# Modulation column blocks computed beside the first projection of layer 0: choice of engine, tile tables and schedule

A Trainium2 kernel in Tile, reviewed for correctness before it was run.

## The reference

~~~python
import jax, jax.numpy as jnp
from jax import lax
import numpy as np
D_MODEL = 2048
BATCH = 1
SEQ = 256
DEPTH = 2
CTX_LEN = 256
GRID_W = 64
CHUNK = 128
EPS = 1e-6
A_HEADS = 4
A_DIM = 128
A_WIDTH = A_HEADS * A_DIM
B_HEADS = 8
B_KV_HEADS = 2
HEAD_DIM = 128
B_GROUP = B_HEADS // B_KV_HEADS
B_WIDTH = B_HEADS * HEAD_DIM
B_KV_WIDTH = B_KV_HEADS * HEAD_DIM
WINDOW = 128
ROPE_THETA = 10000.0
ROPE_FREQS = HEAD_DIM // 4
C_GROUPS = 4
C_DIM = 128
C_WIDTH = C_GROUPS * C_DIM
MIX_WIDTH = A_WIDTH + B_WIDTH + C_WIDTH
SPLIT_SIZES = (A_WIDTH, A_WIDTH, A_WIDTH, B_WIDTH, B_KV_WIDTH, B_KV_WIDTH, B_WIDTH, C_WIDTH, C_WIDTH)
IN_COLS = 3 * A_WIDTH + 2 * B_WIDTH + 2 * B_KV_WIDTH + 2 * C_WIDTH
NEG_INF = -1e30
kernel_name = "hybrid_gmlp_swa_fnet_diffusion_trunk"
def rmsnorm(x, g):
    xf = x.astype(jnp.float32)
    y = xf * lax.rsqrt(jnp.mean(xf * xf, axis=-1, keepdims=True) + EPS)
    return (y * g.astype(jnp.float32)).astype(x.dtype)
def split_cols(proj):
    idx, acc = [], 0
    for s in SPLIT_SIZES[:-1]:
        acc += s
        idx.append(acc)
    return jnp.split(proj, idx, axis=-1)
def rope_tables(row, col):
    freqs = ROPE_THETA ** (-jnp.arange(ROPE_FREQS, dtype=jnp.float32) / ROPE_FREQS)
    ang = jnp.stack([row.astype(jnp.float32)[:, None] * freqs,
                     col.astype(jnp.float32)[:, None] * freqs], axis=1)
    ang = jnp.broadcast_to(ang[:, :, None, :], (ang.shape[0], 2, 2, ROPE_FREQS))
    ang = ang.reshape(ang.shape[0], HEAD_DIM)
    return jnp.cos(ang), jnp.sin(ang)
def rope_2d(x, cos, sin):
    shp = x.shape
    xf = x.astype(jnp.float32).reshape(*shp[:-1], 2, 2, ROPE_FREQS)
    rot = jnp.stack([-xf[..., 1, :], xf[..., 0, :]], axis=-2).reshape(shp)
    out = xf.reshape(shp) * cos[None, :, None, :] + rot * sin[None, :, None, :]
    return out.astype(x.dtype)
def chunk_gmlp(u, v, g_sgu, w_s, b_s):
    bsz, t, _ = v.shape
    nc = t // CHUNK
    vn = rmsnorm(v, g_sgu).reshape(bsz, nc, CHUNK, A_HEADS, A_DIM)
    mixed = jnp.einsum('hpq,bcqhd->bcphd', w_s, vn) + b_s.T[None, None, :, :, None]
    return u * mixed.reshape(bsz, t, A_WIDTH)
def fourier_mix(xc, w_f, b_f):
    bsz, t, _ = xc.shape
    xg = xc.reshape(bsz, t, C_GROUPS, C_DIM).astype(jnp.float32)
    y = jnp.fft.fft2(xg, axes=(1, 3), norm='ortho').real.astype(xc.dtype)
    y = jnp.einsum('btgc,gcd->btgd', y, w_f) + b_f
    return y.reshape(bsz, t, C_WIDTH)
def sink_column(sink, shape_prefix):
    s = sink.astype(jnp.float32).reshape(B_KV_HEADS, B_GROUP)
    return jnp.broadcast_to(s[:, :, None, None], shape_prefix + (1,))
def window_attention(q, k, v, k_ctx, v_ctx, sink):
    bsz, s, _, dh = q.shape
    nb = s // CHUNK
    scale = dh ** -0.5
    pad = ((0, 0), (CHUNK, CHUNK), (0, 0), (0, 0))
    kp = jnp.pad(k, pad).reshape(bsz, nb + 2, CHUNK, B_KV_HEADS, dh)
    vp = jnp.pad(v, pad).reshape(bsz, nb + 2, CHUNK, B_KV_HEADS, dh)
    kw = jnp.concatenate([kp[:, :-2], kp[:, 1:-1], kp[:, 2:]], axis=2)
    vw = jnp.concatenate([vp[:, :-2], vp[:, 1:-1], vp[:, 2:]], axis=2)
    qb = q.reshape(bsz, nb, CHUNK, B_KV_HEADS, B_GROUP, dh)
    s_loc = jnp.einsum('bnqkgd,bnjkd->bnkgqj', qb, kw).astype(jnp.float32) * scale
    s_ctx = jnp.einsum('bnqkgd,bmkd->bnkgqm', qb, k_ctx).astype(jnp.float32) * scale
    a = jnp.arange(CHUNK)[:, None]
    j = jnp.arange(3 * CHUNK)[None, :]
    blk = jnp.arange(nb)[:, None, None]
    key_pos = blk * CHUNK - CHUNK + j
    mask = (jnp.abs(j - CHUNK - a) <= WINDOW)[None] & (key_pos >= 0) & (key_pos < s)
    s_loc = jnp.where(mask[None, :, None, None], s_loc, NEG_INF)
    sk = sink_column(sink, (bsz, nb, B_KV_HEADS, B_GROUP, CHUNK))
    n_ctx = k_ctx.shape[1]
    p = jax.nn.softmax(jnp.concatenate([sk, s_ctx, s_loc], axis=-1), axis=-1)
    p_ctx = p[..., 1:1 + n_ctx].astype(v.dtype)
    p_loc = p[..., 1 + n_ctx:].astype(v.dtype)
    o = (jnp.einsum('bnkgqm,bmkd->bnqkgd', p_ctx, v_ctx)
         + jnp.einsum('bnkgqj,bnjkd->bnqkgd', p_loc, vw))
    return o.reshape(bsz, s, B_WIDTH)
def context_attention(q, k, v, sink):
    bsz, n, _, dh = q.shape
    qg = q.reshape(bsz, n, B_KV_HEADS, B_GROUP, dh)
    s = jnp.einsum('blkgd,bmkd->bkglm', qg, k).astype(jnp.float32) * (dh ** -0.5)
    sk = sink_column(sink, (bsz, B_KV_HEADS, B_GROUP, n))
    p = jax.nn.softmax(jnp.concatenate([sk, s], axis=-1), axis=-1)[..., 1:].astype(v.dtype)
    o = jnp.einsum('bkglm,bmkd->blkgd', p, v)
    return o.reshape(bsz, n, B_WIDTH)
def mixer_branches(proj, attn_fn, g_sgu, w_s, b_s, w_f, b_f):
    a_u, a_v, a_g, b_q, b_k, b_v, b_g, c_x, c_g = split_cols(proj)
    y_a = chunk_gmlp(jax.nn.gelu(a_u), jax.nn.gelu(a_v), g_sgu, w_s, b_s) * jax.nn.silu(a_g)
    y_b = attn_fn(b_q, b_k, b_v) * jax.nn.silu(b_g)
    y_c = fourier_mix(c_x, w_f, b_f) * jax.nn.silu(c_g)
    return jnp.concatenate([y_a, y_b, y_c], axis=-1)
def heads(t, n_heads):
    return t.reshape(t.shape[0], t.shape[1], n_heads, HEAD_DIM)
def setup_inputs(seed: int = 0) -> dict:
    key = jax.random.key(seed)
    ks = jax.random.split(key, 20)
    nrm = jax.random.normal
    f32 = jnp.float32
    return {
        "x": nrm(ks[0], (BATCH, SEQ, D_MODEL), f32),
        "c": nrm(ks[1], (BATCH, D_MODEL), f32),
        "ctx": nrm(ks[2], (BATCH, CTX_LEN, D_MODEL), f32),
        "c_ctx": nrm(ks[3], (D_MODEL,), f32),
        "w_mod": nrm(ks[4], (DEPTH, D_MODEL, 3 * D_MODEL), f32) * D_MODEL ** -0.5,
        "b_mod": nrm(ks[5], (DEPTH, 3 * D_MODEL), f32) * 0.01,
        "g_pre": 1.0 + 0.01 * nrm(ks[6], (DEPTH, D_MODEL), f32),
        "g_post": 1.0 + 0.01 * nrm(ks[7], (DEPTH, D_MODEL), f32),
        "w_in": nrm(ks[8], (DEPTH, D_MODEL, IN_COLS), f32) * D_MODEL ** -0.5,
        "w_out": nrm(ks[9], (DEPTH, MIX_WIDTH, D_MODEL), f32) * MIX_WIDTH ** -0.5,
        "g_sgu": 1.0 + 0.01 * nrm(ks[10], (DEPTH, A_WIDTH), f32),
        "w_sgu": nrm(ks[11], (DEPTH, A_HEADS, CHUNK, CHUNK), f32) * CHUNK ** -0.5,
        "b_sgu": nrm(ks[12], (DEPTH, A_HEADS, CHUNK), f32) * 0.01,
        "sink": nrm(ks[13], (DEPTH, B_HEADS), f32) * 0.5,
        "w_fourier": nrm(ks[14], (DEPTH, C_GROUPS, C_DIM, C_DIM), f32) * C_DIM ** -0.5,
        "b_fourier": nrm(ks[15], (DEPTH, C_GROUPS, C_DIM), f32) * 0.01,
    }
def reference(x, c, ctx, c_ctx, w_mod, b_mod, g_pre, g_post, w_in, w_out,
              g_sgu, w_sgu, b_sgu, sink, w_fourier, b_fourier):
    s = x.shape[1]
    rows = s // GRID_W
    row = jnp.repeat(jnp.arange(rows), GRID_W)
    col = jnp.tile(jnp.arange(GRID_W), rows)
    cos, sin = rope_tables(row, col)
    silu_c = jax.nn.silu(c)
    silu_cc = jax.nn.silu(c_ctx)
    for l in range(DEPTH):
        last = l == DEPTH - 1
        shift, scale, gate = jnp.split(silu_c @ w_mod[l] + b_mod[l], 3, axis=-1)
        shift_c, scale_c, gate_c = jnp.split(silu_cc @ w_mod[l] + b_mod[l], 3, axis=-1)
        h = rmsnorm(x, g_pre[l]) * (1.0 + scale[:, None]) + shift[:, None]
        h_c = rmsnorm(ctx, g_pre[l]) * (1.0 + scale_c) + shift_c
        proj = h @ w_in[l]
        proj_c = h_c @ w_in[l]
        pc = split_cols(proj_c)
        k_ctx = heads(pc[4], B_KV_HEADS)
        v_ctx = heads(pc[5], B_KV_HEADS)
        sink_l = sink[l]
        def latent_attn(bq, bk, bv):
            q = rope_2d(heads(bq, B_HEADS), cos, sin)
            k = rope_2d(heads(bk, B_KV_HEADS), cos, sin)
            return window_attention(q, k, heads(bv, B_KV_HEADS), k_ctx, v_ctx, sink_l)
        y = mixer_branches(proj, latent_attn, g_sgu[l], w_sgu[l], b_sgu[l],
                           w_fourier[l], b_fourier[l])
        y = rmsnorm(y @ w_out[l], g_post[l])
        x_new = x + gate[:, None] * y
        if not last:
            def ctx_attn(bq, bk, bv):
                return context_attention(heads(bq, B_HEADS), heads(bk, B_KV_HEADS),
                                         heads(bv, B_KV_HEADS), sink_l)
            y_c = mixer_branches(proj_c, ctx_attn, g_sgu[l], w_sgu[l], b_sgu[l],
                                 w_fourier[l], b_fourier[l])
            y_c = rmsnorm(y_c @ w_out[l], g_post[l])
            ctx = ctx + gate_c * y_c
        x = x_new
    return x
_drawn_inputs = setup_inputs
def setup_inputs(seed=0):
    import zlib
    import numpy as np
    out = dict(_drawn_inputs(seed))
    spreads = {}
    factors = {'b_mod': 3.051,
     'g_pre': 5.301,
     'g_post': 7.411,
     'g_sgu': 8.0,
     'b_sgu': 8.0,
     'sink': 8.0,
     'b_fourier': 8.0}
    for name, (base, spread) in spreads.items():
        noise = np.random.default_rng([zlib.crc32(name.encode()), seed]).standard_normal(out[name].shape)
        drawn = base * np.exp(spread * noise) if base else spread * noise
        out[name] = __import__('jax').numpy.asarray(drawn.astype(out[name].dtype))
    for name, factor in factors.items():
        out[name] = (out[name] * factor).astype(out[name].dtype)
    return out
~~~

## The kernel before

This version passed the check below.

Parts that the change does not touch are left out, as marked.

~~~python
from contextlib import ExitStack
import concourse.bass as bass
import concourse.tile as tile
from concourse import mybir
from concourse._compat import with_exitstack
F32 = mybir.dt.float32
F32R = mybir.dt.float32r
BF16 = mybir.dt.bfloat16
AF = mybir.ActivationFunctionType
ALU = mybir.AluOpType
P = 128
D = 2048
KT = D // P
S = 256
T = 2 * S
EPS = 1e-6
SCALE = 128 ** -0.5
NEG = -1e30
ORDER = [0, 1, 2, 3, 12, 13, 14, 15, 4, 5, 6, 7, 8, 9, 10, 11]
PAIRS, ALONE = [0], list(range(KT))
COL = dict(au=0, av=512, ag=1024, q=1536, k=2560, v=2816, bg=3072, cx=4096, cg=4608)
def units():
# ... lines 23 to 34 left out
UNITS = units()
UIDX = {}
for _i, _u in enumerate(UNITS):
    UIDX.setdefault(_u[0], []).append(_i)
CONST = [("ident", 128), ("sel", 2), ("selq", 32), ("cos", 256), ("sin", 256), ("cc", 128), ("sc", 128),
         ("m0", 128), ("ct", 256), ("nst", 256)]
# ... lines 41 to 44 left out
NCONST = _o
NFIRST = 162
NKEEP = COFF["m0"][0]
VEC = [("bmod", 48), ("gpre", 16), ("gpost", 16), ("gsgu", 4), ("bf", 4)]
# ... lines 49 to 52 left out
NVEC = _o
@with_exitstack
def trunk_kernel(ctx: ExitStack, tc: tile.TileContext, xT, xhalf, cT, wss, wsl, wmod, win, wout0, wout1, const, vec, rows,
                 wmat, bs, sink, out):
    nc = tc.nc
    V, A, G, PE, DMA = nc.vector, nc.scalar, nc.gpsimd, nc.tensor, nc.sync
    pool = ctx.enter_context(tc.tile_pool(name="sb", bufs=1))
    psum = ctx.enter_context(tc.tile_pool(name="ps", bufs=1, space=bass.MemoryType.PSUM))
    W2K = 7
    cnt = [0]
    def sb(shape, dt, tag, bufs=1):
        cnt[0] += 1
        return pool.tile(shape, dt, tag=tag, bufs=bufs, name=f"{tag}_{cnt[0]}")
    def w2k(shape, dt=F32):
        return sb(shape, dt, "w2k", W2K)
    def mm_ps(name="mm"):
        cnt[0] += 1
        return psum.tile([P, 512], F32, tag="mm", bufs=6, name=f"ps_{name}_{cnt[0]}")
    def ms_ps(name="ms"):
        cnt[0] += 1
        return psum.tile([P, 512], F32, tag="ms", bufs=2, name=f"ps_{name}_{cnt[0]}")
# ... lines 74 to 80 left out
    mhalf = mhalf8[:, 0:4]
    V.memset(mhalf, -0.5)
    zero8 = sb([P, 8], F32, "zero8")
    V.memset(zero8, 0.0)
    zero4 = zero8[:, 0:4]
    msx = mhalf8[:, 4:6]
    cs = sb([P, KT, 2], F32, "cs")
    cpad = sb([P, KT, 32], F32, "kt0")
    V.memset(cpad, 0.0)
    unit = sb([P, 4, 2, 16], F32, "red", 2).rearrange("p (u a) b c -> p u (a b c)", u=2)[:, :, 0:32]
    V.memset(unit, 0.0)
    for i in range(2):
        V.memset(unit[:, i, i:i + 1], 1.0)
    class low:
        def __init__(self, n):
            self.n = n
        def __enter__(self):
            self.p = tc.cur_priority
            tc.cur_priority = self.p + self.n
        def __exit__(self, *a):
            tc.cur_priority = self.p
    def cc(name):
        o, w = COFF[name]
        return cst[:, o - P:o - P + w]
    def vc(l, name):
        o, w = VOFF[name]
        return vecs[:, l, o:o + w]
    identr = sb([P, P], F32R, "identr")
    ident = identr.bitcast(F32)
    gs = [sb([P, KT, 2], F32, f"gs{l}") for l in range(2)]
    sh = [sb([P, KT, 2], F32, f"sh{l}") for l in range(2)]
    gg0 = sb([P, KT, 2], F32, "gg0")
    g1 = []
    def mod_cols(l, cb, ps8):
        what, j0 = cb // 4, (cb % 4) * 4
        b = vc(l, "bmod")[:, cb * 4:cb * 4 + 4].unsqueeze(2).to_broadcast([P, 4, 2])
        sl = slice(j0, j0 + 4)
        if what == 0:
            V.tensor_tensor(out=sh[l][:, sl], in0=ps8, in1=b, op=ALU.add)
        else:
            dst = (gs[l] if what == 1 else gg0)[:, sl]
            g = vc(l, "gpre" if what == 1 else "gpost")[:, sl].unsqueeze(2).to_broadcast([P, 4, 2])
            V.scalar_tensor_tensor(out=dst, in0=ps8, scalar=1.0 if what == 1 else 0.0, in1=b,
                                   op0=ALU.add, op1=ALU.add)
            V.tensor_tensor(out=dst, in0=dst, in1=g, op=ALU.mult)
    class Mod:
        N = 2 * P
        def __init__(self, k):
            self.k, self.done, self.ps = k, 0, None
        def load(self):
            k, self.w = self.k, []
            for kg in range(4):
                odd = ("hh14 hl14", "hh15 hl15") if k < 8 else ("yo0 yo1", "yo2 yo3")
                tags = (("mraw", "mraw", "macc", "vv"), ("mg", "mgl") + odd)[k % 2][kg].split()
                step = 4 // len(tags)
                for kk, tag in zip(range(0, 4, step), tags):
                    w = sb([P, step, self.N], F32, tag, 2 if tag == "mraw" else 1)
                    DMA.dma_start(w, wsl[ALONE.index(k), kg][:, kk:kk + step])
                    self.w += [w[:, i] for i in range(step)]
        def rounds(self, n=4):
            if self.ps is None:
                self.ps = ms_ps("mod")
            for kg in range(self.done, self.done + n):
                for kk in range(4):
                    PE.matmul(self.ps[32 * kk:32 * kk + 32, 0:self.N], cpad[:, kg * 4 + kk], self.w[kg * 4 + kk],
                              start=kg == 0, stop=kg == 3, tile_position=(0, 32 * kk))
            self.done += n
        def turn(self):
            self.r = w2k([P, self.N])
            V.transpose(self.r, self.ps[:, 0:self.N])
        def cols(self):
            ps = ms_ps("modc")
            rv = self.r.rearrange("p (j q c) -> p j q c", q=4, c=32)
            for q in range(4):
                PE.matmul(ps[32 * q:32 * q + 32, 0:4], cc("selq"), rv[:, :, q, 0:2], start=True, stop=True,
                          tile_position=(0, 32 * q))
            mod_k(self.k, ps[:, 0:4].rearrange("p (j s) -> p j s", s=2))
    def mod_k(k, v):
        bm = vc(0, "bmod")
        V.scalar_tensor_tensor(out=gs[0][:, k], in0=v[:, 0], scalar=1.0, in1=bm[:, 16 + k:17 + k].to_broadcast([P, 2]),
                               op0=ALU.add, op1=ALU.add)
        V.tensor_tensor(out=gs[0][:, k], in0=gs[0][:, k], in1=vc(0, "gpre")[:, k:k + 1].to_broadcast([P, 2]),
                        op=ALU.mult)
        V.tensor_tensor(out=sh[0][:, k], in0=v[:, 1], in1=bm[:, k:k + 1].to_broadcast([P, 2]), op=ALU.add)
    class Aside(Mod):
        def __init__(self, k, tag, at):
            super().__init__(k)
            self.at, self.w = at, []
            self.acc = sb([P, 2, self.N], F32, tag)
        def load_piece(self):
            i = len(self.w)
            self.w.append(sb([P, 2, self.N], F32, RING[self.at + i]))
            DMA.dma_start(self.w[i], wsl[ALONE.index(self.k), i // 2][:, i % 2 * 2:i % 2 * 2 + 2])
        def step(self, i):
            for kk in range(2 * i, 2 * i + 2 if i < BYDVE[self.k] else 0):
                for s in range(2):
                    if kk == 0:
                        V.tensor_scalar(out=self.acc[:, s], in0=self.w[i][:, kk % 2], scalar1=cs[:, kk, s:s + 1],
                                        scalar2=None, op0=ALU.mult)
                    else:
                        V.scalar_tensor_tensor(out=self.acc[:, s], in0=self.w[i][:, kk % 2], scalar=cs[:, kk, s:s + 1],
                                               in1=self.acc[:, s], op0=ALU.mult, op1=ALU.add)
        def rounds(self, n=4):
            self.done += n
            if self.done == 4:
                self.ps = ms_ps("mod")
                todo = [(cpad[:, kk], self.w[kk // 2][:, kk % 2]) for kk in range(2 * BYDVE[self.k], KT)]
                todo += [(unit[:, s], self.acc[:, s]) for s in range(2)]
                for i, (st, mv) in enumerate(todo):
                    c = slice(32 * (i % 4), 32 * (i % 4) + 32)
                    PE.matmul(self.ps[c, 0:self.N], st, mv, start=i < 4, stop=i >= len(todo) - 4,
                              tile_position=(0, 32 * (i % 4)))
    def mod_dve(l, cb, red):
        acc = sb([P, 2, 512], F32, "macc")
        for kg in range(4):
            for kk in range(4):
                if kk % 2 == 0:
                    w = sb([P, 2, 512], F32, "mraw", 2)
                    DMA.dma_start(w, wmod[(cb - 8) if l == 0 else 4 + cb, kg][:, kk:kk + 2])
                for s in range(2):
                    c = cs[:, kg * 4 + kk, s:s + 1]
                    if kg == 0 and kk == 0:
                        V.tensor_scalar(out=acc[:, s], in0=w[:, kk % 2], scalar1=c, scalar2=None, op0=ALU.mult)
                    else:
                        V.scalar_tensor_tensor(out=acc[:, s], in0=w[:, kk % 2], scalar=c, in1=acc[:, s],
                                               op0=ALU.mult, op1=ALU.add)
                if kk % 2 and (kg < 3 or kk < 3):
                    yield
        t = sb([P, 2, 512], F32, "mraw", 2)
        for s in range(2):
            V.transpose(t[:, s], acc[:, s])
            V.tensor_reduce(out=red[:, s], in_=t[:, s].rearrange("p (b j) -> p b j", j=32),
                            axis=mybir.AxisListType.X, op=ALU.add)
        yield
    def mod_four(l, cbs):
        red = sb([P, 4, 2, 16], F32, "red", 2)
        for i, cb in enumerate(cbs):
            yield from mod_dve(l, cb, red[:, i])
        later.add(mod_end(l, cbs, red), 45.0)
    def mod_end(l, cbs, red):
        ps = ms_ps("modc")
        for q in range(4):
            PE.matmul(ps[32 * q:32 * q + 32, 0:32], cc("selq"),
                      red.rearrange("p c s (j q) -> p c s j q", q=4)[:, :, :, :, q], start=True, stop=True,
                      tile_position=(0, 32 * q))
        for i, cb in enumerate(cbs):
            mod_cols(l, cb, ps[:, 8 * i:8 * i + 8].rearrange("p (s j) -> p j s", s=2))
        yield 0.0
    def mod_gate1():
        for c, tag in enumerate(("ctrh", "ctrl", "nstrh", "nstrl")):
            acc = sb([P, 512], F32, tag)
            for kk in range(KT):
                if kk % 2 == 0:
                    w = sb([P, 2, 512], F32, "mraw", 2)
                    DMA.dma_start(w, wmod[12 + c, kk // 4][:, kk % 4:kk % 4 + 2])
                if kk == 0:
                    V.tensor_scalar(out=acc, in0=w[:, 0], scalar1=cs[:, 0, 0:1], scalar2=None, op0=ALU.mult)
                else:
                    V.scalar_tensor_tensor(out=acc, in0=w[:, kk % 2], scalar=cs[:, kk, 0:1], in1=acc,
                                           op0=ALU.mult, op1=ALU.add)
                if kk % 2 and kk < KT - 1:
                    yield
            g1.append(acc)
            yield
    def gate1(c):
        r = [sb([P, 512], F32, tag) for tag in ("ws", "bsb")]
        for i in range(2):
            DMA.dma_start(r[i], rows[None, i, c * 512:(c + 1) * 512].to_broadcast([P, 512]))
        parts = split_into(w2k([P, 512], F32R), w2k([P, 512], F32R), g1[c])
        yield YG
        ps = ms_ps("gate")
        for i, t in enumerate(parts):
            PE.matmul(ps, state["ones"], t, start=i == 0, stop=i == 1)
        V.tensor_tensor(out=g1[c], in0=r[0], in1=ps, op=ALU.add)
        V.tensor_tensor(out=g1[c], in0=g1[c], in1=r[1], op=ALU.mult)
        yield 0.0
    def mod_rest():
        yield from mod_four(0, range(8, 12))
        yield from mod_four(1, range(4, 8))
        yield from mod_four(1, range(0, 4))
        while "acc" not in state:
            yield
        yield from mod_gate1()
    state = {"ctx": [], "phase": "", "owed": 0.0}
    mods = mod_rest()
    LAG = 400
    YF = [5.0, 2.8], [6.6, 6.4]
    RATE = dict(au0=2, cx0=2.2, ag0=2.2, cg0=2.2, k0=2, v0=2, q0=1.8, bg0=2.2, out0=2.8,
                k1=2.5, v1=2.5, q1=1, bg1=0.3, out1=1.4)
    NEAR = [0] * 14 + [1, 2, 3]
    LOADS = [1, 1, 1, 2, 1, 1, 1, 1, 1, 0, 2, 0, 1, 1, 1, 0]
    SPLITS = [1, 1, 1, 2, 0, 1, 1, 1, 1, 1, 0, 2, 0, 1, 1, 1]
    ASIDE = {10: {5: 2, 6: 2, 7: 2, 8: 2}, 14: {8:1, 9: 2, 10: 2, 11: 1, 12: 2}}
    BYDVE = {10: 7, 14: 7}
    RING = "ctrl nstrl kt1 ws bsb hh11 hl11 ctrl yo8 nstrl kt1 ws bsb yo9 yo10 yo11".split()
    LOWC = 60
    YT = 3.0
    GATES = {2: 0, 14: 1}, {14: 2}, {12: 3}, {}
    YG = 6.5
    WARM = 4
    YH = 2.0
    NX, LATE = 4, 12
    YX, YC, YE = [2.4, 1.4, 1.8], 1.5, 5.0
    YQ, YA, YB = [5.5, 6.0], [10.0, 8.6], [3.8, 4.0]
    def pace():
        state["owed"] += RATE.get(state["phase"], 0.0) / 2
        while state["owed"] >= 1:
            state["owed"] -= 1
            with low(LAG), tc.issue_after(W.last.ins):
                next(mods, None)
    class Later:
        def __init__(self):
            self.now, self.tasks = 0.0, []
        def add(self, gen, delay=0.0):
            self.tasks.append([self.now + delay, gen])
        def step(self, t):
            d = next(t[1], None)
            if d is None:
                self.tasks.remove(t)
            else:
                t[0] = max(t[0], self.now) + d
        def tick(self, dt):
            self.now += dt
            for t in list(self.tasks):
                if t[0] <= self.now:
                    self.step(t)
        def flush(self):
            while self.tasks:
                self.step(min(self.tasks, key=lambda t: t[0]))
    later = Later()
    HELD, EARLY = 2, 2
    OUT = list(range(8, KT)) + list(range(8))
    NHI, NLO, NRAW = 4, 4, 3
    TAIL = [(("hl0 hl1", 1), ("hl2 hl3", 1)), (("hl4 hl5", 1), ("hl6 hl7", 1)),
            (("mraw", 2), ("mraw", 2)), (("macc", 1), ("ws bsb", 1)),
            (("yo8 yo9", 1), ("yo10 yo11", 1)), (("yo12 yo13", 1), ("yo14 yo15", 1))]
    TAILRAW = ["hl8 hl9", "hl10 hl11", "hl12 hl13", "hl14 hl15"]
    AU2 = [(("hh12 hl12", 1), ("hh13 hl13", 1)), (("yo4 yo5", 1), ("yo6 yo7", 1))]
    BACK = 8
    class Stream:
        AHEAD = 3
        def __init__(self):
            self.src, self.out, self.pos, self.stop = [], [], 0, 0
            self.raws = []
            self.place, self.behind, self.twin = {}, {}, set()
            for l in range(2):
                def half(name, i, h):
                    return win[l, UIDX[name][i], h]
                for i in range(2):
                    a = [half("av", 2 * i, 0), half("au01", i, 0), half("av", 2 * i, 1),
                         half("av", 2 * i + 1, 0), half("au01", i, 1), half("av", 2 * i + 1, 1)]
                    if l == 0:
                        a.insert(3 - i, half("au2", 0, i))
                        self.place[len(self.src) + 3 - i] = AU2[i]
                    self.src += a
                for i, u in enumerate(UNITS):
                    if u[0] not in ("av", "au01") + ("au2",) * (l == 0):
                        if u[0] == "v":
                            self.twin.update((len(self.src), len(self.src) + 1))
                        self.src += [win[l, i, 0], win[l, i, 1]]
                if l == 0:
                    self.src += [wout0[j, i] for j in OUT for i in range(2)]
                else:
                    self.src += [wout1[c, i] for c in range(4) for i in range(8)]
                if l == 0:
                    n = len(self.src) - 2 * HELD
                    self.place[n] = (("mraw", 2), ("mraw", 2))
                    self.place[n + 1] = (("macc", 1), ("mg", 1))
            for i, tags in enumerate(TAIL):
                self.place[len(self.src) - len(TAIL) + i] = tags
            self.raw_place = {len(self.src) - len(TAILRAW) + i: tags for i, tags in enumerate(TAILRAW)}
        def load(self):
            n = len(self.raws)
            if n in self.raw_place:
                r = [sb([P, 512], F32, tag) for tag in self.raw_place[n].split()]
                for i, t in enumerate(r):
                    DMA.dma_start(t, self.src[n][:, i * 512:(i + 1) * 512])
            else:
                r = sb([P, 1024], F32, "raw", NRAW)
                DMA.dma_start(r, self.src[n])
            self.raws.append(r)
        def emitting(self, cut=1024):
            if len(self.raws) == len(self.out):
# ... lines 364 to 369 left out
            tags = self.place.get(n, (("whi", NHI), ("wlo", NLO)))
            hi, lo = ([sb([P, 1024 // len(t[0].split())], F32R, tag, t[1]) for tag in t[0].split()] for t in tags)
            self.out.append((hi, lo))
            cut = min(cut, 1024 // max(len(hi), len(lo), len(r) if isinstance(r, list) else 1))
            for i in range(0, 1024, cut):
# ... lines 375 to 384 left out
        def twins(self, r):
            self.out.append([sb([P, 2, 2, 256], F32R, tag, n) for tag, n in (("whi", NHI), ("wlo", NLO))])
            for i, t in enumerate(self.out[-1]):
                rc = r[:, i * 512:(i + 1) * 512].rearrange("p (k c) -> p k c", c=256)
# ... lines 389 to 403 left out
    W = Stream()
# ... lines 405 to 408 left out
    def part(w, c):
# ... lines 410 to 414 left out
        return of(w[0]), of(w[1])
    split = {}
    def split_into(hi, lo, src):
        A.copy(hi, src)
# ... lines 419 to 480 left out
    FULL, LAT, CTX = slice(0, T), slice(0, S), slice(S, T)
    PASS = 0.648 / T
    def tunit(n, sl=None):
        sl = slice(0, n) if sl is None else sl
        ps = mm_ps("t")
        for k in range(KT):
            if k % 8 == 0:
                w = W.next()
            c = slice((k % 8) * P, (k % 8 + 1) * P)
            mm3(ps[:, sl], part(w, c), (hh[k][:, sl], hl[k][:, sl]), k == 0, k == KT - 1)
            later.tick(PASS * n)
        return ps
    def mm2(ps, w, h, k):
        PE.matmul(ps, w[0], h, start=k == 0, stop=False)
        PE.matmul(ps[:, 0:S], w[1], h[:, 0:S], start=False, stop=k == KT - 1)
    def joined(ps):
        t = sb([P, S], F32, "join", 2)
        A.copy(t, ps[:, S:T])
        V.tensor_tensor(out=t, in0=t, in1=ps[:, 0:S], op=ALU.add)
        return t
    def tunit1(streams):
        pss = [mm_ps("t") for _ in streams]
        for k in range(KT):
            if k % 8 == 0:
                w = W.next()
            for s, ps in zip(streams, pss):
                mm2(ps, part(w, slice((k % 8) * P, (k % 8 + 1) * P)), (hh, hl)[s][k], k)
                later.tick(PASS * S)
        return [joined(ps) for ps in pss]
    def hold_unit(ws, sl):
        ps = mm_ps("t")
        for k in range(KT):
            c = slice((k % 8) * P, (k % 8 + 1) * P)
            mm3(ps[:, sl], part(ws[k // 8], c), (hh[k][:, sl], hl[k][:, sl]), k == 0, k == KT - 1)
            later.tick(PASS * (sl.stop - sl.start))
        return ps
    blocks = [(k, 2) for k in range(0, 8, 2)] + [(k, 1) for k in range(8, KT)]
    def layer(l):
        last = l == 1
        n = S if last else T
        nt = n // P
        ysl = (lambda k: y1[k] if k < 4 else yo[k][:, S:T]) if last else (lambda k: yo[k])
        y1 = {}
        if last:
            a = sb([P, 4, 256], F32, "macc")
            c = [sb([P, 2, S], F32, f"kt{j}") for j in range(2)]
            for j in range(4):
                y1[j], y1[12 + j] = a[:, j], c[j // 2][:, j % 2]
        ytmp = (lambda k: y1.get(k)) if last else ysl
        av = [mm_ps("av") for _ in range(nt)]
        au = [mm_ps("au") for _ in range(2)] + [ms_ps("au") for _ in range(1 - l)]
        ws_ = {}
        def take(k, which=(0,)):
            for i in which:
                if k % (2, 4, 8)[i] == 0:
                    ws_[i] = W.next()
        def start_av(k, ts):
            avw = ws_[0]
            c = slice((k % 2) * 512, (k % 2 + 1) * 512)
            for t in ts:
                sl = slice(t * P, (t + 1) * P)
                mm3(av[t], h_of(l, k, sl), part(avw, c), k == 0, k == KT - 1)
        def start_au(k, heads=(0, 1, 2)):
            for j in heads[:3 - l]:
                if j == 2:
                    c, auw = slice((k % 8) * P, (k % 8 + 1) * P), ws_[2]
                else:
                    c, auw = slice((k % 4) * 256 + j * P, (k % 4) * 256 + (j + 1) * P), ws_[1]
                if last:
                    mm2(au[j], part(auw, c), hh[k], k)
                else:
                    mm3(au[j], part(auw, c), (hh[k], hl[k]), k == 0, k == KT - 1)
            later.tick(PASS * 512 * nt + PASS * n * 2)
        def some(ps, st, mv, which, start=False):
            for a, b in which:
                PE.matmul(ps, st[a], mv[b], start=start and (a, b) == (0, 0), stop=False)
        def first_av(k, ts, which):
            for t in ts:
                some(av[t], h_of(0, k, slice(t * P, (t + 1) * P)), part(ws_[0], slice((k % 2) * 512, (k % 2 + 1) * 512)),
                     which, k == 0)
        def first_au(k, which):
            for j in range(2):
                some(au[j], part(ws_[1], slice((k % 4) * 256 + j * P, (k % 4) * 256 + (j + 1) * P)), (hh[k], hl[k]),
                     which, k == 0)
        if l == 0:
            mod, at = {}, 0
            for k in range(KT):
                def splits(n):
                    for _ in range(n):
                        W.emit()
                def next_h():
                    if k + 1 < KT:
                        make_h(0, k + 1, rb0, [0, 1])
                if k % 2 == 0:
                    take(k)
                if k + 1 < KT and k + 1 not in ASIDE:
                    mod[k + 1] = Mod(k + 1)
                    mod[k + 1].load()
                for _ in range(LOADS[k]):
                    W.load()
                for j, beside in ASIDE.items():
                    if k + 1 == min(beside):
                        mod[j] = Aside(j, f"{('ctr', 'nstr')[at // 8 % 2]}h", at)
                        at += 8
                    for _ in range(beside.get(k + 1, 0)):
                        mod[j].load_piece()
                def beside():
                    for j in ASIDE:
                        if k in ASIDE[j]:
                            n = sum(ASIDE[j][i] for i in ASIDE[j] if i < k)
                            for i in range(n, n + ASIDE[j][k]):
                                mod[j].step(i)
                m = mod.get(k + 1)
                if k == 0:
                    start_av(0, (0, 1))
                    m.rounds()
                    m.turn()
                    start_av(0, (2,))
                    m.cols()
                    start_av(0, (3,))
                    e = W.emitting(512)
                    next(e)
                    take(0, (1,))
                    first_au(0, ((0, 0), (0, 1)))
                    next_h()
                    list(e)
                elif k == 1:
                    start_av(1, (0, 1))
                    m.rounds(3)
                    first_au(0, ((1, 0),))
                    m.rounds(1)
                    m.turn()
                    start_av(1, (2,))
                    m.cols()
                    start_av(1, (3,))
                    e = W.emitting(512)
                    next(e)
                    start_au(1, (0, 1))
                    next_h()
                    list(e)
                elif k == 2:
                    first_av(2, (0, 1), ((0, 0), (1, 0)))
                    m.rounds(3)
                    first_av(2, (0, 1), ((0, 1),))
                    start_av(2, (2,))
                    m.rounds(1)
                    m.turn()
                    start_av(2, (3,))
                    e = W.emitting(512)
                    next(e)
                    next(e)
                    m.cols()
                    start_au(2, (0, 1))
                    next_h()
                    list(e)
                    ws_[2] = W.next()
                    for i in range(k + 1):
                        start_au(i, (2,))
                else:
                    start_av(k, range(nt // 2))
                    if m:
                        m.rounds()
                        m.turn()
                    if k < KT - 2:
                        splits(min(SPLITS[k], 1))
                    start_av(k, range(nt // 2, nt))
                    if m:
                        m.cols()
                    next_h()
                    splits(SPLITS[k] if k >= KT - 2 else max(SPLITS[k] - 1, 0))
                    if k == KT - 2:
                        first_stage.close()
                    beside()
                    if k == KT - 3:
                        A.activation(sb([P, 4], F32, "es", 2), zero4, AF.Gelu_apprx_tanh)
                    if k >= KT - 2:
                        for _ in range(2):
                            with low(LAG), tc.issue_after(W.last.ins):
                                next(mods)
                    take(k, (1, 2))
                    start_au(k)
        for i, (k0, nk) in enumerate(blocks if l else ()):
            for k in range(k0, k0 + nk):
                made = make_h(1, k, rbs[0], [0])
                if k + NX < KT:
                    x1_of(k + NX)
            if i == 0:
                with tc.issue_after(made[0].ins), tc.issue_after(made[1].ins):
                    state["late"]()
# ... lines 670 to 675 left out
        if l == 0:
# ... lines 677 to 679 left out
            with low(LOWC):
                for name in ("m0", "ct", "nst"):
# ... lines 682 to 684 left out
                    if w == P:
                        split[name] = sb([P, 2, P], BF16, f"{name}r")
                        raw0 = raw
                        A.copy(split[name][:, 0], raw)
                    else:
                        split[name] = split_of(raw, f"{name}r")
        ws = sb([P, 4, P], F32, "ws")
        DMA.dma_start(ws, wmat[l, 0])
        wf = w2k([P, 4, P])
        DMA.dma_start(wf, wmat[l, 1])
        bsb = sb([P, 4, P], F32, "bsb")
        DMA.dma_start(bsb, bs[l][None].to_broadcast([P, 4, P]))
        skb = sb([P, 8], F32, "skb")
        DMA.dma_start(skb, sink[l][None].to_broadcast([P, 8]))
        nskb = sb([P, 8], F32, "nskb")
        V.tensor_scalar(out=nskb, in0=skb, scalar1=-1.0, scalar2=None, op0=ALU.mult)
        def turn_mask():
            ps = ms_ps("mask")
            PE.transpose(ps[:, 0:P], raw0, ident)
            A.copy(split["m0"][:, 1], ps[:, 0:P])
            yield 0.0
        def branch_a():
# ... lines 707 to 718 left out
            for h in range(4):
                ps = ms_ps("mix")
                for t in range(nt):
                    PE.matmul(ps[:, t * P:(t + 1) * P], vt[t][:, h * P:(h + 1) * P], ws[:, h], start=True, stop=True)
                m = w2k([P, nt, P])
                V.scalar_tensor_tensor(out=m, in0=ps[:, 0:n].rearrange("p (t q) -> p t q", q=P),
                                       scalar=vc(l, "gsgu")[:, h:h + 1],
                                       in1=bsb[:, h].unsqueeze(1).to_broadcast([P, nt, P]),
                                       op0=ALU.mult, op1=ALU.add)
                V.tensor_tensor(out=ytmp(h), in0=ytmp(h), in1=m.rearrange("p t q -> p (t q)"), op=ALU.mult)
# ... lines 729 to 740 left out
        def fourier(g, ps):
# ... lines 742 to 752 left out
            for s in range(n // S):
# ... lines 754 to 762 left out
                for j, nm in enumerate(("ct", "nst")):
                    mm3(zs, [m[:, j] for m in a1], split[nm], j == 0, j == 1)
            A.activation(ytmp(12 + g), z[:, 0:n], AF.Identity, bias=vc(l, "bf")[:, g:g + 1])
        def rope(hi, lo, ps, ctx=None):
# ... lines 767 to 782 left out
        def attention(h, ps):
# ... lines 784 to 788 left out
            for b in range(2):
                s = mm_ps("sc")
                mm3(s, part(q, slice(b * P, (b + 1) * P)), kt[g], True, True)
                edge = s[:, (1 - b) * P:(2 - b) * P]
                V.tensor_tensor(out=edge, in0=edge, in1=split["m0"][:, b], op=ALU.add)
                sc.append((s, T))
                V.tensor_reduce(out=mx[:, b:b + 1], in_=s, axis=mybir.AxisListType.X, op=ALU.max)
            if not last:
                s = mm_ps("scc")
                for b in range(2):
                    mm3(s[:, b * S:(b + 1) * S], part(q, slice(S + b * P, S + (b + 1) * P)),
                        part(kt[g], CTX), True, True)
                sc.append((s, S))
                V.tensor_reduce(out=mx[:, 2:4], in_=s.rearrange("p (b k) -> p b k", k=S),
                                axis=mybir.AxisListType.X, op=ALU.max)
# ... lines 804 to 810 left out
            for i, (s, w) in enumerate(sc):
                p = w2k([P, T])
                for b in range(T // w):
                    c = i + b
                    A.activation(p[:, b * w:(b + 1) * w], s[:, b * w:(b + 1) * w], AF.Exp, scale=SCALE,
                                 bias=nm[:, c:c + 1], accum_out=den[:, c:c + 1])
                prob.append(p)
            V.tensor_tensor(out=den[:, :nt], in0=den[:, :nt], in1=es[:, :nt], op=ALU.add)
            V.reciprocal(den[:, :nt], den[:, :nt])
# ... lines 820 to 826 left out
            def pv(half):
                for j in range(2):
                    kk = 2 * half + j
                    dst, kv = (o[:, LAT], kk) if half < 2 else (o[:, CTX], 2 + j)
                    mm3(dst, part(vv, slice(kv * 256 + g * P, kv * 256 + (g + 1) * P)),
                        part(pts[half], slice(j * S, (j + 1) * S)), kk in (0, 4), kk in (3, 5))
            halves = 2 if last else 3
            for half in range(halves):
                tp = ms_ps("tp")
                for j in range(2):
                    for b in range(2):
                        kk = 2 * half + j
                        src = prob[b][:, kk * P:(kk + 1) * P] if half < 2 else \
                            prob[2][:, b * S + j * P:b * S + (j + 1) * P]
                        PE.transpose(tp[:, (2 * j + b) * P:(2 * j + b + 1) * P], src, ident)
                pts.append(split_into(w2k([P, 512], F32R), w2k([P, 512], F32R), tp))
                if half == 0:
                    o = mm_ps("o")
# ... lines 845 to 883 left out
        for j in range(2):
            pss = tunit1([0, 1]) if last else [tunit(T)]
            kt.append((sb([P, T], F32R, f"kt{j}"), sb([P, T], F32R, ("ws", "bsb")[j])))
            rope(*kt[j], *pss)
        state["phase"] = f"v{l}"
# ... lines 889 to 936 left out
    def out_proj():
        acc = sb([P, T], F32, "acc")
        cross = sb([P, T], F32, "kt1")
        state["phase"] = "out0"
        groups = [OUT[i] // 4 for i in range(0, KT, 4)]
# ... lines 942 to 952 left out
        for j in OUT[KT - HELD:]:
            held.append([W.next(), W.next()])
            ps = hold_unit(held[-1], LAT)
            yo[j] = sb([P, T], F32, f"yo{j}")
# ... lines 957 to 969 left out
    def finish():
        x1 = {}
        def turn():
            for j, tag in enumerate(("vv", "mg", "mgl", "kt0 kt1")):
                tag = tag.split()
                tl = [sb([P, 2 // len(tag), 512], F32, t) for t in tag]
                for t in range(2):
# ... lines 977 to 1029 left out
        for c in range(4):
# ... lines 1031 to 1033 left out
            for k in range(KT + back):
                if k < KT:
                    if k % 2 == 0:
                        w.append(W.next())
                    products(c, k, 0, pss[0])
                if k == KT - 1:
# ... lines 1040 to 1088 left out
    def boundary_ctx(acc):
# ... lines 1090 to 1109 left out
        for i, k in enumerate([12, 13, 14, 15] + list(range(12))):
            make_h(1, k, r, [1])
            state["ctx"].append(k)
            if i % 2:
                yield YH
    LOWB = 100
# ... lines 1116 to 1125 left out
    EN = mybir.EngineType
    first_stage = ExitStack()
    with tc.manual_schedule(engines={EN.PE}):
# ... lines 1129 to 1135 left out
        V.memset(wz, 0.0)
        A.activation(cs, ct, AF.Silu)
        V.tensor_copy(cpad[:, :, 0:2], cs)
        sq, idle = mm_ps("rs2"), mm_ps("idle")
        for k in range(KT):
# ... lines 1141 to 1200 left out
def kernel(x, c, ctx, c_ctx, w_mod, b_mod, g_pre, g_post, w_in, w_out, g_sgu, w_sgu, b_sgu, sink,
# ... lines 1202 to 1207 left out
    A = np.ascontiguousarray
# ... lines 1209 to 1238 left out
    for name, a in arrays.items():
        ins[f"in_{name}_dram"] = a
        args.append(nc.dram_tensor(f"in_{name}_dram", a.shape, _mybir.dt.from_np(a.dtype), kind="ExternalInput").ap())
    args.append(nc.dram_tensor("out_0_dram", (S, D), _mybir.dt.from_np(np.dtype("float32")),
# ... lines 1243 to 1249 left out
~~~

## The change

The layer-0 modulation vector is built block by block while the first projection runs, and a few blocks are summed on an elementwise engine instead of by TensorE matmuls. The change gives each such block its own entry for piece tiles (`RING`) and accumulator (`SUMS`), and lets `Aside` issue its sums on GpSimd for blocks in `POOLED` and on VectorE otherwise. The second side block becomes 15 instead of 14, with its loads and sums spread over trips 8 to 13. Block 14 returns to the ordinary `Mod` path.

~~~diff
--- before.py
+++ after.py
@@ -162,30 +162,31 @@
         V.tensor_tensor(out=gs[0][:, k], in0=gs[0][:, k], in1=vc(0, "gpre")[:, k:k + 1].to_broadcast([P, 2]),
                         op=ALU.mult)
         V.tensor_tensor(out=sh[0][:, k], in0=v[:, 1], in1=bm[:, k:k + 1].to_broadcast([P, 2]), op=ALU.add)
     class Aside(Mod):
-        def __init__(self, k, tag, at):
+        def __init__(self, k):
             super().__init__(k)
-            self.at, self.w = at, []
-            self.acc = sb([P, 2, self.N], F32, tag)
+            self.w, self.E = [], G if k in POOLED else V
+            self.acc = sb([P, 2, self.N], F32, SUMS[k])
         def load_piece(self):
             i = len(self.w)
-            self.w.append(sb([P, 2, self.N], F32, RING[self.at + i]))
+            self.w.append(sb([P, 2, self.N], F32, RING[self.k].split()[i]))
             DMA.dma_start(self.w[i], wsl[ALONE.index(self.k), i // 2][:, i % 2 * 2:i % 2 * 2 + 2])
         def step(self, i):
-            for kk in range(2 * i, 2 * i + 2 if i < BYDVE[self.k] else 0):
+            for kk in range(2 * i, 2 * i + 2 if i < PARTS else 0):
                 for s in range(2):
                     if kk == 0:
-                        V.tensor_scalar(out=self.acc[:, s], in0=self.w[i][:, kk % 2], scalar1=cs[:, kk, s:s + 1],
-                                        scalar2=None, op0=ALU.mult)
+                        self.E.tensor_scalar(out=self.acc[:, s], in0=self.w[i][:, kk % 2], scalar1=cs[:, kk, s:s + 1],
+                                             scalar2=None, op0=ALU.mult)
                     else:
-                        V.scalar_tensor_tensor(out=self.acc[:, s], in0=self.w[i][:, kk % 2], scalar=cs[:, kk, s:s + 1],
-                                               in1=self.acc[:, s], op0=ALU.mult, op1=ALU.add)
+                        self.E.scalar_tensor_tensor(out=self.acc[:, s], in0=self.w[i][:, kk % 2],
+                                                    scalar=cs[:, kk, s:s + 1], in1=self.acc[:, s],
+                                                    op0=ALU.mult, op1=ALU.add)
         def rounds(self, n=4):
             self.done += n
             if self.done == 4:
                 self.ps = ms_ps("mod")
-                todo = [(cpad[:, kk], self.w[kk // 2][:, kk % 2]) for kk in range(2 * BYDVE[self.k], KT)]
+                todo = [(cpad[:, kk], self.w[kk // 2][:, kk % 2]) for kk in range(2 * PARTS, KT)]
                 todo += [(unit[:, s], self.acc[:, s]) for s in range(2)]
                 for i, (st, mv) in enumerate(todo):
                     c = slice(32 * (i % 4), 32 * (i % 4) + 32)
                     PE.matmul(self.ps[c, 0:self.N], st, mv, start=i < 4, stop=i >= len(todo) - 4,
@@ -269,11 +270,14 @@
                 k1=2.5, v1=2.5, q1=1, bg1=0.3, out1=1.4)
     NEAR = [0] * 14 + [1, 2, 3]
     LOADS = [1, 1, 1, 2, 1, 1, 1, 1, 1, 0, 2, 0, 1, 1, 1, 0]
     SPLITS = [1, 1, 1, 2, 0, 1, 1, 1, 1, 1, 0, 2, 0, 1, 1, 1]
-    ASIDE = {10: {5: 2, 6: 2, 7: 2, 8: 2}, 14: {8:1, 9: 2, 10: 2, 11: 1, 12: 2}}
-    BYDVE = {10: 7, 14: 7}
-    RING = "ctrl nstrl kt1 ws bsb hh11 hl11 ctrl yo8 nstrl kt1 ws bsb yo9 yo10 yo11".split()
+    ASIDE = {10: {5: 2, 6: 2, 7: 2, 8: 2},
+             15: {9: 2, 10: 2, 11: 1, 12: 2, 13: 1}}
+    POOLED, PARTS = (9, 13), 7
+    RING = {9: "hh12 hl12 hl10 hh13 hh12 hl12 hl10 hh13", 10: "ctrl nstrl kt1 ws bsb hh11 hl11 ctrl",
+            13: "yo4 yo5 yo6 yo7 yo4 yo5 yo6 yo7", 15: "yo8 nstrl kt1 ws bsb yo9 yo10 yo11"}
+    SUMS = {9: "hh10", 10: "ctrh", 13: "hl13", 15: "nstrh"}
     LOWC = 60
     YT = 3.0
     GATES = {2: 0, 14: 1}, {14: 2}, {12: 3}, {}
     YG = 6.5
@@ -562,9 +566,9 @@
             for j in range(2):
                 some(au[j], part(ws_[1], slice((k % 4) * 256 + j * P, (k % 4) * 256 + (j + 1) * P)), (hh[k], hl[k]),
                      which, k == 0)
         if l == 0:
-            mod, at = {}, 0
+            mod = {}
             for k in range(KT):
                 def splits(n):
                     for _ in range(n):
                         W.emit()
@@ -579,10 +583,9 @@
                 for _ in range(LOADS[k]):
                     W.load()
                 for j, beside in ASIDE.items():
                     if k + 1 == min(beside):
-                        mod[j] = Aside(j, f"{('ctr', 'nstr')[at // 8 % 2]}h", at)
-                        at += 8
+                        mod[j] = Aside(j)
                     for _ in range(beside.get(k + 1, 0)):
                         mod[j].load_piece()
                 def beside():
                     for j in ASIDE:
~~~

## The check

The check is the build for the chip, then a run in the instruction-level simulator with its race detector on. The run must end, and the outputs must be finite and agree with the reference within bounds. The ways it can end:

A. it passes
B. a data race: two accesses to the same memory (SBUF, PSUM or DRAM) that nothing orders, a PSUM bank conflict among them
C. a semaphore race: a wait that different increments can meet, or an increment or clear that is not ordered with a wait and can change what the wait sees
D. deadlock or hang: instructions wait on each other for ever, whether the build finds the cycle, the simulator stops, or the run times out
E. NaN or inf turns up in an output or on the way
F. wrong values: finite, but they differ from the reference by more than the check allows
G. a read of memory that was never written or still holds another tile's data, or an access out of bounds
H. the build refuses the kernel: no space, an operand or instruction that the hardware rules do not allow, or a check of the builder such as low-precision accumulation
I. the chip stops the program with an error

## The review, before the run

**What runs.** `ASIDE` holds only 10 and 15. `POOLED = (9, 13)`, but neither block is in `ASIDE`, so both still go through `Mod(k + 1)`. `self.E` is therefore always `V`. The `RING` and `SUMS` entries for 9 and 13 create no tiles, so their overlaps with `AU2` (hh12, hl12, hh13, hl13, yo4 to yo7) never arise. No GpSimd instruction is added.

**Block 15, trip by trip.**
- It is created at k=8, since `min(beside)` is 9. Loads run at k=8 to 12 with counts 2, 2, 1, 2, 1, which makes eight pieces for eight `RING[15]` names.
- Steps run at k=9 to 13. Pieces 0 to 6 are summed by the end of k=12, and `step(7)` at k=13 is empty because `i < PARTS` fails.
- `mod.get(15)` is used at k=14. `rounds()` has four entries: cpad rows 14 and 15, plus two `unit` sums. Each has start and stop set in its own 32-partition quadrant, so all four quadrants that `turn` reads are written.
- `m.cols()` precedes `next_h()`, so `gs[0][:, 15]` and `sh[0][:, 15]` exist before `make_h(0, 15, ...)`.

**Block 14 as `Mod`.**
- It loads at the top of k=13 into mraw, mraw, macc and vv. Their last visible user is `Mod(12)`, read by PE at k=11.
- The next visible user of mraw and macc is `mod_dve`, through `next(mods)` at k=14. That is after the k=13 `rounds()` in code order, so its first writes wait for the PE reads. `pace()` cannot start it earlier, because the phase is still `""` with rate 0.
- `vv` is next needed after the loop.

**Tags shared by 10 and 15.**
- nstrl: block 10's piece is summed at k=5 and block 15's is loaded at k=8.
- kt1 and ws: summed at k=6, loaded at k=9.
- bsb: summed at k=7, loaded at k=10.
- ctrl: piece 0 of block 10 is summed at k=5. Piece 7 is loaded at k=7 and read by PE at k=9.
- hh11 and hl11: summed at k=7 and k=8. `make_h` for 11 comes at k=10.
- nstrh and yo11 are now held until k=14 instead of k=13. Their later users (split constants, layer outputs) follow the loop.
- In each case Tile orders the reuse, and the earlier reader precedes the later writer in code. No slot cycle forms with PE in program order.

**Longer life of `unit` and `cpad`.** `unit` is now read at k=14. It has tag `red` with two slots. The first `mod_four` takes the other slot, and the second comes much later. `cpad` (tag kt0) was already read at k=14 by the old `Mod(15)`.

**PSUM.** The third au tile holds one `ms` bank from k=2, leaving one for `mod` and then `modc`. `turn` reads `mod` before `cols` writes `modc`. The sequence at k=13 and k=14 is the same as before.

**Space and shapes.** No new tag is instantiated. Pieces are `[P, 2, 256]` as before. `wsl[ALONE.index(15), i // 2]` is the slab the old `Mod(15)` read.

**Numerics.** Blocks 14 and 15 exchange two fp32 summation methods that the passing version already used.

**Python.** `self.w, self.E = [], G if k in POOLED else V` parses as a pair. The tables are closure names bound before any `Aside` exists. `at` and `BYDVE` have no remaining use in the visible code.

**Least trusted place.** The new `Mod(14)` load at k=13 hands mraw and macc to `mod_dve` one trip later. The code order closes it. What remains is unseen code that might name `BYDVE` or use vv, mraw or macc around k=12 to 14.

Chances: A 93%, B 1%, C 0.5%, D 2%, E 0.5%, F 1%, G 1%, H 1%, I 0%.
Forecast: A

## The result

The version passed the check.

## An earlier try

An earlier version of this change deadlocked:

~~~text
DeadlockException: Deadlock detected!
Tile skb_1282_7215 (needed by I-7216, InstDMACopy from kernel.py::701) is waiting for a slot of tag 'skb' of pool 'sb' (bufs=1); all of that tag's slots are held by skb_341_1577.
Tile hl12_131_535 (needed by I-536, InstDMACopy from kernel.py::173) is waiting for a slot of tag 'hl12' of pool 'sb' (bufs=1); all of that tag's slots are held by hl12_116_481.
If the tiles on a line above must be live at the same time, raise bufs= for their tag or give some of them another tag.
  line 1247, in kernel: with _tile.TileContext(nc) as tc:
~~~

From that version to this one:

~~~diff
--- before.py
+++ after.py
@@ -265,21 +265,21 @@
     state = {"ctx": [], "phase": "", "owed": 0.0}
     mods = mod_rest()
     LAG = 400
     YF = [5.0, 2.8], [6.6, 6.4]
     RATE = dict(au0=2, cx0=2.2, ag0=2.2, cg0=2.2, k0=2, v0=2, q0=1.8, bg0=2.2, out0=2.8,
                 k1=2.5, v1=2.5, q1=1, bg1=0.3, out1=1.4)
     NEAR = [0] * 14 + [1, 2, 3]
     LOADS = [1, 1, 1, 2, 1, 1, 1, 1, 1, 0, 2, 0, 1, 1, 1, 0]
     SPLITS = [1, 1, 1, 2, 0, 1, 1, 1, 1, 1, 0, 2, 0, 1, 1, 1]
-    ASIDE = {9: {4: 2, 5: 2, 6: 2, 7: 2}, 10: {5: 2, 6: 2, 7: 2, 8: 2}, 13: {8: 2, 9: 2, 10: 2, 11: 2},
+    ASIDE = {10: {5: 2, 6: 2, 7: 2, 8: 2},
              15: {9: 2, 10: 2, 11: 1, 12: 2, 13: 1}}
-    POOLED, PARTS = (), 7
+    POOLED, PARTS = (9, 13), 7
     RING = {9: "hh12 hl12 hl10 hh13 hh12 hl12 hl10 hh13", 10: "ctrl nstrl kt1 ws bsb hh11 hl11 ctrl",
             13: "yo4 yo5 yo6 yo7 yo4 yo5 yo6 yo7", 15: "yo8 nstrl kt1 ws bsb yo9 yo10 yo11"}
     SUMS = {9: "hh10", 10: "ctrh", 13: "hl13", 15: "nstrh"}
     LOWC = 60
     YT = 3.0
     GATES = {2: 0, 14: 1}, {14: 2}, {12: 3}, {}
     YG = 6.5
     WARM = 4
     YH = 2.0
~~~

## Why

**What the earlier try decides.** It shared the new classes and tables, and the shown difference is `ASIDE` and `POOLED`. It had blocks 9 and 13 in `ASIDE` with `POOLED` empty, so VectorE did every side sum. The passing version has only 10 and 15 in `ASIDE`. GpSimd is not what separates the two.

**The hl12 wait, in code order.**
- Holder first. `Stream` places the fourth stream entry, `half("au2", 0, 0)`, by `AU2[0]`: high part in hh12 and hl12, low part in hh13 and hl13. It is emitted no later than `ws_[2] = W.next()` in trip k=2.
- `start_au` reads it for head 2 at k=0 to 7, since `take` renews `ws_[2]` only at k=8. If `part` cuts by column, hl12 serves k=4 to 7. That fits hl12, and not hh12, being named.
- Waiter second. Line 173 counts out to the DMA in `load_piece`. Of the blocks in `ASIDE`, only block 9 has hl12 in its `RING`, as piece 1 (trip k=3) and piece 5 (trip k=5).
- The names differ by 15. Between pieces 1 and 5 the printed code alone asks for more than 15 numbered tiles: after piece 1 in k=3, three for rounds, turn and cols; in k=4, six for `Mod(5)`, one raw, four pieces, the accumulator of block 10 and three more; in k=5, four for `Mod(6)`. So the waiter is piece 1 and the holder the `AU2` tile.

Piece 1 therefore waits for TensorE to reach `start_au(7)`. The message does not print the edge that closes the cycle. If sync DMAs keep code order in the first stage, `Mod(5)`'s load sits behind piece 1 and TensorE waits for it at k=4. If VectorE keeps code order, `step(1)` at k=4 blocks the `turn` of later blocks. Only `engines={EN.PE}` is shown. The skb line is a layer-1 request for a layer-0 slot, probably a consequence.

Block 13 carried a second hazard (not run alone). `AU2[1]` places its entry in yo4 to yo7 by k=8, for use to k=15. Piece 5 then wants yo5 at k=9, while TensorE needs its sum at k=12, before `start_au(15)`.

**Why this version holds.**
- `ASIDE` names 10 and 15 only, and both loops walk `ASIDE`. Nothing reads `RING[9]`, `RING[13]` or their `SUMS`; `POOLED` matches no block created as `Aside`.
- The side blocks' tags match the version before. Block 10 keeps the first eight of the old ring and `ctrh`. Block 15 takes the last eight and `nstrh`, as block 14 did.
- Block 15: pieces load at k=8 to 12 as 2, 2, 1, 2, 1. Sums end at k=12, and `rounds` runs at k=14.
- With `PARTS` at 7, `todo` has two weight rows and two `unit` sums: four matmuls, one per 32-partition strip. `PARTS = 8` would leave two, so `turn` would read strips this group never wrote (not run).
- Block 14 through `Mod` uses mraw, mraw, macc and vv at k=13. The earlier user is `Mod(12)`, read at k=11. The next visible user of mraw and macc is `next(mods)` at k=14, behind the k=13 matmuls in code order.

**Not settled.** Which ordering closed the earlier cycle, whether either removed block would work alone with other tags, and whether GpSimd sums would work: none was run. The change's effect on speed is not shown.

## On a chip

The pass covers the build, the simulated order and the values; no chip run is shown. The code adds no GpSimd work, since `POOLED` matches no block created as `Aside`, so the change puts no new GpSimd instruction on the exclusive port pair that the Trainium skill's page "SBUF — State Buffer" describes between VectorE and GpSimd. Real timing of the shifted loads and sums remains open.

## The review in hindsight

The forecast was right. The deciding step was the first paragraph: "neither block is in `ASIDE`, so both still go through `Mod(k + 1)`", followed by the remark that the `RING` overlaps with `AU2` "never arise". The earlier try shows that very overlap deadlocking on hl12 with blocks 9 and 13 active, so that check was the one that mattered.

The trip-by-trip counts for block 15 and the hand-over of mraw and macc from `Mod(14)` to `mod_dve` also stand. One thing could have been shorter: the eight tags and the accumulator tag of block 15 equal those block 14 had in the passing version, which settles most of the tag questions at once.

The statement "No slot cycle forms with PE in program order" names TensorE only. The sentence before it, that "the earlier reader precedes the later writer in code", is the one that also covers another engine or a DMA queue that keeps code order. Block 9 in the earlier try broke that order: piece 1 is requested at k=3, while the holder is read up to k=7.

## What to carry to other kernels

When a kernel borrows tags whose proper owner comes later, list every other writer of each tag, including placement tables such as `AU2`, and find the holder's last reader. If that reader comes after the borrower's load in code, check whether the reader's engine must pass work that depends on that load, or on anything queued behind it, to get there. When tables hold entries that nothing activates, first settle which keys are live.
